# A change to a kernel

A Trainium2 kernel in Tile for eight cores. Each change is traced through the code before it is run; then its result is given, and at the end why.

## The inputs

From the reference program:

~~~python
D_MODEL = 1024
BATCH = 1
SEQ = 512
DEPTH = 1
D_MIX = D_MODEL
N_HEADS_A = 8
HEAD_DIM_A = 64
D_A = N_HEADS_A * HEAD_DIM_A
N_IDX_HEADS = 8
IDX_DIM = 32
TOPK_MAX = 256
Q_BLOCK = 128
N_HEADS_M = 4
HEAD_DIM_M = 128
D_M = N_HEADS_M * HEAD_DIM_M
CONV_K = 4
CHUNK = 64
N_GROUPS = 4
EXPERTS_PER_GROUP = 8
N_EXPERTS = N_GROUPS * EXPERTS_PER_GROUP
TOP_K_EXPERTS = 2
D_EXPERT = 256
D_PLE = 256
LN_EPS = 1e-5
NEG_BIG = -1e30
DEEPNORM_ALPHA = (2.0 * DEPTH) ** 0.25
DEEPNORM_BETA = (8.0 * DEPTH) ** -0.25
IN_SPLITS = (D_A, D_A, D_A, N_IDX_HEADS * IDX_DIM, IDX_DIM, N_IDX_HEADS, D_M, D_M, D_M, D_M, N_HEADS_M, N_HEADS_M)
D_IN_PROJ = 3 * D_A + N_IDX_HEADS * IDX_DIM + IDX_DIM + N_IDX_HEADS + 4 * D_M + 2 * N_HEADS_M
kernel_name = 'hymba_dsa_mlstm_hiermoe_deepnorm'
~~~

The reference program's inputs, by name, type and shape, before any split over the cores:

~~~text
x: bfloat16 [1, 512, 1024]
p: bfloat16 [1, 1, 512, 256]
w_in: bfloat16 [1, 1024, 3888]
b_igate: bfloat16 [1, 4]
b_fgate: bfloat16 [1, 4]
conv_w: bfloat16 [1, 4, 1024]
conv_b: bfloat16 [1, 1024]
gn_w: bfloat16 [1, 512]
w_out: bfloat16 [1, 1024, 1024]
ln1_g: bfloat16 [1, 1024]
ln1_b: bfloat16 [1, 1024]
router_group_w: bfloat16 [1, 1024, 4]
router_group_b: bfloat16 [1, 4]
router_expert_w: bfloat16 [1, 1024, 32]
router_expert_b: bfloat16 [1, 32]
expert_w_gate: bfloat16 [1, 32, 1024, 256]
expert_w_up: bfloat16 [1, 32, 1024, 256]
expert_w_down: bfloat16 [1, 32, 256, 1024]
ln2_g: bfloat16 [1, 1024]
ln2_b: bfloat16 [1, 1024]
ple_gate_w: bfloat16 [1, 1024, 1024]
ple_proj_w: bfloat16 [1, 256, 1024]
~~~

## The kernel

This version passes the check below. Parts that the changes do not touch are left out, as marked.

~~~python
import numpy as np
from concourse import mybir, bass
AF = mybir.ActivationFunctionType
OP = mybir.AluOpType
AX = mybir.AxisListType
F32 = mybir.dt.float32
I32 = mybir.dt.int32
BF = mybir.dt.bfloat16
G8 = [list(range(8))]
CORES = ("core_a", "core_b", "hbm")
BIG = float(2.0 ** 100)
ALPHA = float(2.0 ** 0.25)
EPS = 1e-5
GONE = -3.0e38
CAP = 128
def input_shard_spec():
    return {
        "x": (None, CORES, None),
        "p": (None, None, CORES, None),
        "gn_w": (None, CORES),
        "b_igate": (None, ("core_a", "core_b")),
        "b_fgate": (None, ("core_a", "core_b")),
        "expert_w_gate": (None, CORES, None, None),
        "expert_w_up": (None, CORES, None, None),
        "expert_w_down": (None, CORES, None, None),
    }
def _tables():
    import ml_dtypes
    bf = ml_dtypes.bfloat16
    i128 = np.arange(128)
    i512 = np.arange(512)
    caus = np.zeros((8, 128, 256), np.float32)
    for c in range(8):
        for h in range(2):
            rows = c * 64 + np.arange(64)
            keys = h * 256 + np.arange(256)
            caus[c, h * 64:(h + 1) * 64] = np.where(keys[None, :] <= rows[:, None], 0.0, -BIG)
    up = (i128[:, None] <= i128[None, :]).astype(np.float32)
    ii = np.zeros((128, 128), np.float32)
    for h in range(2):
        for g in range(2):
            ii[g * 64 + np.arange(64), h * 64 + np.arange(64)] = 1.0
    low = np.zeros((128, 128), np.float32)
    low[np.arange(64), 64 + np.arange(64)] = 1.0
    dmask = np.where(up > 0, 0.0, -BIG)
    iota = np.broadcast_to(1.0 + i128[None, :], (128, 128))
    half = (i128[:, None] < 64)
    tb = np.concatenate([up, np.ones((128, 384)), ii, low, dmask, iota, ii * half, ii * (1 - half)], axis=1)
    slopes = 2.0 ** (-np.arange(1, 9))
    kpos = np.broadcast_to(i512[None, None, :], (1, 8, 512)).astype(np.float32)
    qslope = np.broadcast_to(slopes[None, :, None], (1, 8, 64)).astype(np.float32)
    return dict(caus=caus.astype(bf), tb=tb.astype(bf), kpos=kpos, qslope=qslope,
                tf=np.concatenate([np.eye(128), 0.5 * ii, up], axis=1).astype(np.float32),
                eyeb=np.eye(128).astype(bf))
def kernel(tc, ins, outs):
    nc = tc.nc
    PE, V, S, P, SY = nc.tensor, nc.vector, nc.scalar, nc.gpsimd, nc.sync
    out = outs[0]
    T = {k: nc.inline_tensor(np.ascontiguousarray(v), name="tab_" + k) for k, v in _tables().items()}
    x_d = ins["x"][0]
    w_d = ins["w_in"][0].rearrange("(k p) n -> p k n", p=128)
    tags = {"xg": "vg", "xgT": "xT", "ysd": "kg", "fin": "vg", "wpg": "woutm", "ye": "wT", "Gm": "wtm", "Gc": "wm",
            "Sm": "tok", "u2": "qk", "yr": "widx", "wouta": "widx", "x1": "kf", "u1": "qf", "x2": "xo", "u1T": "wqk"}
    with tc.sbuf_pool(name="c", bufs=1) as C, tc.sbuf_pool(name="w", bufs=2) as W, \
            tc.psum_pool(name="ps", bufs=8) as PS, \
            nc.allow_non_contiguous_dma(reason="small per-head columns"):
        def ps(name="ps", dt=F32):
            return PS.tile([128, 512 if dt == F32 else 1024], dt, name=name, tag="ps")
        def ct(shape, dt, name):
            return C.tile(shape, dt, name=name, tag=tags.get(name, name))
        def big(name):
            return W.tile([128, 512], F32, name=name, tag="big", bufs=4)
        def bass_bf(ap):
            return ap.bitcast(BF)[0:1, 0:1]
        def gate(dst, src):
            P.tensor_copy(dst, src)
        def ld(dst, src, eng=None):
            (eng or SY).dma_start(out=dst, in_=src)
# ... lines 79 to 82 left out
        xo = ct([64, 1024], BF, "xo")
        ld(xo[:], x_d[:, :])
        widx = ct([128, 8, 256], BF, "widx")
# ... lines 86 to 92 left out
        kg = ct([128, 8, 512], F32, "kg")
# ... lines 94 to 96 left out
        epsc = ct([128, 1], F32, "epsc")
# ... lines 98 to 103 left out
        tok = ct([128, 4, 260], F32, "tok")
        P.memset(tok[:, :, 0:1], 1.0)
        zrow = ct([1, 512], F32, "zrow")
# ... lines 107 to 112 left out
        ET = mybir.EngineType
        with tc.manual_schedule(engines={ET.PE, ET.Activation, ET.DVE, ET.Pool, ET.SP}):
# ... lines 115 to 117 left out
            def hold(src):
                ld(bar[0:1, len(holds):len(holds) + 1], src)
                holds.append(src)
# ... lines 121 to 152 left out
            def cols2(lo, c, off, n):
                return w_d[:, :, lo:lo + 2 * c].rearrange("p k (a c) -> p k a c", a=2)[:, :, :, bass.ds(off, n)]
# ... lines 155 to 171 left out
            tb = ct([128, 1280], BF, "tb")
# ... lines 173 to 217 left out
            cb2 = ct([128, 256], BF, "cb2")
            P.tensor_scalar(cb2[:], caus[:], -BIG, None, OP.add)
            w0 = ct([128, 256], F32, "w0")
            state = [0, sc0]
            def topk(n):
                for r in range(state[0], state[0] + n):
                    cur = state[1]
                    V.max(srt[:, 1 + 8 * r:9 + 8 * r], cur[:])
                    if r < 15:
                        nxt = sc1 if r % 2 == 0 else w0
                        V.match_replace(nxt[:], srt[:, 1 + 8 * r:9 + 8 * r], cur[:], GONE)
                        state[1] = nxt
                state[0] += n
            def xk(k):
                return xT[:, k, :]
# ... lines 233 to 263 left out
            def warm(n):
                scr = ps("scr")
                for _ in range(n):
                    PE.matmul(scr[:], eyeb[:], xT[:, 0, :], start=True, stop=True)
            def att_qk(j, i):
                if i == 0:
                    sps[j] = ps("att")
                PE.matmul(sps[j][i * 64:(i + 1) * 64, :], qr[:, 2 * j + i, :], kg[:, 2 * j + i, :], start=True,
                          stop=False, skip_group_check=True)
            cvs, taps = [], {}
            def conv(i):
                zp = zps[i]
                cv = big("cv")
                cvs.append(cv)
                S.activation(cv[:], zp[:], AF.Identity, bias=cw[:, i, 4:5], scale=cw[:, i, 3:4])
                taps[i] = []
                for j in range(1, 4):
                    tap = W.tile([128, 512], F32, name="tap", tag="pr", bufs=4)
                    taps[i].append(tap)
                    S.activation(tap[:, 0:512 - j], zp[:, 0:512 - j], AF.Identity, scale=cw[:, i, 3 - j:4 - j])
                    if (i, j) < (1, 2):
                        conv_add(i, j)
            def conv_add(i, j):
                P.tensor_add(cvs[i][:, j:], cvs[i][:, j:], taps[i][j - 1][:, 0:512 - j])
# ... lines 288 to 331 left out
            V.tensor_tensor_scan(mrow[0:1, :], arow_p[0:1, :], zrow[:], 0.0, OP.max, OP.max)
# ... lines 333 to 340 left out
            hold(bass_bf(qr[0:1, 0, 0:1]))
# ... lines 342 to 373 left out
            for b in range(4):
                n = 512 - b * 128
                D = big("D")
# ... lines 377 to 383 left out
            att_qk(2, 0)
            att_qk(2, 1)
            att_qk(3, 0)
            att_qk(3, 1)
            colp = ps()
# ... lines 389 to 395 left out
            gnh = ct([128, 64], F32, "gnh")
            P.tensor_scalar(gnh[:], gnb[:], 0.5, None, OP.mult)
            P.tensor_scalar(fl[:], fl[:], float(128.0 ** 0.5), None, OP.mult)
            P.tensor_scalar(so[:], so[:], 1.0, None, OP.add)
            P.tensor_mul(so[:], so[:], gnh[:].unsqueeze(1).to_broadcast([128, 4, 64]))
# ... lines 401 to 405 left out
            for b in range(4):
                if b % 2 == 0:
                    hp2 = ps("hp2")
                hp = hp2[:, (b % 2) * 256:(b % 2) * 256 + 129]
# ... lines 410 to 412 left out
            for b in range(4):
                S.activation(dn[:, b:b + 1], hps[b][:, 0:1], AF.Abs)
                S.activation(junk[:], hps[b][:, 1:129], AF.Square, accum_out=gs[:, b:b + 1])
            P.tensor_sub(fl[:], fl[:], dn[:])
            S.activation(fl[:], fl[:], AF.Relu)
            P.tensor_add(dn[:], dn[:], fl[:])
            P.tensor_mul(dn[:], dn[:], dn[:])
            P.tensor_scalar(dn[:], dn[:], 128.0 * EPS, None, OP.mult)
            P.tensor_add(dn[:], dn[:], gs[:])
            S.activation(dn[:], dn[:], AF.Ln, scale=1.0 / 128)
            S.activation(dn[:], dn[:], AF.Exp, scale=-0.5)
# ... lines 424 to 434 left out
            V.tensor_tensor_scan(w0[:], eqm[:], eqm[:], 0.0, OP.add, OP.max)
# ... lines 436 to 441 left out
            V.scalar_tensor_tensor(w0[:], w0[:], rr[:], eqm[:], OP.is_le, OP.mult)
            V.tensor_add(w0[:], w0[:], gtm[:])
            mk = ct([128, 256], BF, "mk")
            V.scalar_tensor_tensor(mk[:], w0[:], BIG, cb2[:], OP.mult, OP.add)
            prs, dgs, pTs, yas, sts = {}, {}, {}, {}, {}
            def att_m(j):
                sp = sps[j]
                for f in range(2):
                    PE.matmul(sp[:, f * 256:(f + 1) * 256], tb[:, 1024 + f * 128:1152 + f * 128], mk[:],
                              start=False, stop=True, skip_group_check=True)
            def att_a(j):
                sp = sps[j]
                st = sts[j] = W.tile([128, 4], F32, name="st", bufs=4)
                V.reduce_max(st[:, 0:1], sp[:], axis=AX.X, negate=True)
                pr = prs[j] = W.tile([128, 512], F32, name="pr", tag="pr", bufs=4)
                S.activation(pr[:], sp[:], AF.Exp, bias=st[:, 0:1], accum_out=st[:, 1:2])
            def att_n(j):
                st = sts[j]
                V.reciprocal(st[:, 1:2], st[:, 1:2])
                dg = dgs[j] = W.tile([128, 128], F32, name="dg", bufs=3)
                V.tensor_scalar(dg[:], eye, st[:, 1:2], None, OP.mult)
            def att_b(j):
                pt = ps()
                for s in range(4):
                    PE.matmul(pt[:, s * 128:(s + 1) * 128], prs[j][:, s * 128:(s + 1) * 128], dgs[j][:], start=True, stop=True)
                pT = pTs[j] = big("pT")
                if j % 2:
                    V.tensor_copy(pT[:], pt[:])
                else:
                    S.copy(pT[:], pt[:])
            def att_c(j):
                op = ps()
                for i in range(2):
                    for s in range(4):
                        PE.matmul(op[i * 64:(i + 1) * 64, 0:64], vg[:, 2 * j + i, s, :],
                                  pTs[j][:, s * 128 + i * 64:s * 128 + (i + 1) * 64], start=(s == 0), stop=(s == 3))
                ya = yas[j] = W.tile([128, 2, 64], BF, name="ya", bufs=4)
                S.copy(ya[:, 0, :], op[:, 0:64])
                V.tensor_sub(ya[:, 1, :], op[:, 0:64], ya[:, 0, :])
            def att_d(j):
                for l in range(2):
                    for n in range(2):
                        PE.matmul(mx[n * 64:(n + 1) * 64, :], yas[j][:, l, :], wouta[:, j, n * 512:(n + 1) * 512],
                                  start=(j == 0 and l == 0), stop=(j == 3 and l == 1))
            def mix_m(js):
                for j in js:
                    for l in range(2):
                        for n in range(2):
                            PE.matmul(mx[n * 64:(n + 1) * 64, :], ymr[:, j, l, :], woutm[:, j, n * 512:(n + 1) * 512],
                                      start=False, stop=False)
            for j in range(4):
                att_m(j)
            warm(4)
            att_a(0)
            att_a(1)
            att_n(0)
            att_a(2)
            att_n(1)
            att_a(3)
            att_b(0)
            yt = ps()
            for b in range(4):
                S.mul(ym[:, b, :], hps[b][:, 65:129], dn[:, b:b + 1])
                P.tensor_mul(ym[:, b, :], ym[:, b, :], so[:, b, :])
                PE.transpose(yt[0:64, b * 128:(b + 1) * 128], ym[:, b, :], eye)
            att_n(2)
            att_b(1)
            yst = ct([64, 8, 2, 64], BF, "yst")
            ytv = yt[0:64, :].rearrange("p (S t) -> p S t", S=8)
            S.copy(yst[:, :, 0, :], ytv)
            V.tensor_sub(yst[:, :, 1, :], ytv, yst[:, :, 0, :])
            ymr = ct([128, 4, 2, 64], BF, "ymr")
            with tc.collective(replica_groups=G8, shared_outs=[ymr[:]], sems=1) as cc:
                inc = cc.remote_dma_broadcast_einops(ymr[:].rearrange("p j l t -> p j (l t)"), yst[:].rearrange("p S l t -> p S (l t)").rearrange_multi_partition("(j q) S f -> j q S f", q=16),
                                                     remote_sem=cc.sems[0], rearrange="R j q S f -> S (R q) j f")
                cc.wait_inc(cc.sems[0], inc, acquire=[ymr[:]])
            att_n(3)
# ... lines 519 to 521 left out
            mx = ps("mx")
            att_d(0)
            att_b(3)
            att_c(2)
            att_d(1)
            att_c(3)
            att_d(2)
            gf = ct([128, 2, 8], F32, "gf")
            P.tensor_copy(gf[:], gbc[:])
            rwg = ct([128, 2, 8, 36], F32, "rwg")
            for i in range(2):
                P.tensor_mul(rwg[:, i], rwb[:], gf[:, i, :].unsqueeze(2).to_broadcast([128, 8, 36]))
# ... lines 534 to 537 left out
            rcs = ct([64, 72], F32, "rcs")
            V.tensor_copy(rcs[:, 0:36], rcp[0:64, 0:36])
            V.tensor_add(rcs[:, 36:72], rcp[0:64, 36:72], rbb[:])
            mix_m(range(4))
            att_d(3)
            hold(ymr[0:1, 0, 0, 0:1])
# ... lines 544 to 548 left out
        def ln_stats(stats_src, mv):
            ls = W.tile([128, 2, 6], F32, name="ls")
            for i, s_ in enumerate(stats_src):
                V.bn_stats(ls[:, i, :], s_)
            V.bn_aggr(mv[:, 0:2], ls[:, 0:len(stats_src), :])
            V.scalar_tensor_tensor(mv[:, 1:2], mv[:, 0:1], mv[:, 0:1], mv[:, 1:2], OP.mult, OP.add)
            pp = ps()
            PE.matmul(pp[:, 0:2], pair, mv[:, 0:2], start=True, stop=True)
            V.tensor_copy(mv[:, 2:4], pp[:, 0:2])
            V.scalar_tensor_tensor(mv[:, 4:5], mv[:, 2:3], mv[:, 2:3], mv[:, 3:4], OP.mult, OP.subtract)
            S.activation(mv[:, 5:6], mv[:, 4:5], AF.Ln, bias=epsc[:], scale=-1.0)
            S.activation(mv[:, 5:6], mv[:, 5:6], AF.Exp, scale=-0.5)
        u1 = ct([128, 512], F32, "u1")
        V.scalar_tensor_tensor(u1[:], xh[:], ALPHA, mx[:], OP.mult, OP.add)
        mv1 = ct([128, 8], F32, "mv1")
        ln_stats([u1[:]], mv1)
        u1p = ps()
        for j in range(4):
            PE.transpose(u1p[:, j * 128:(j + 1) * 128], u1[:, j * 128:(j + 1) * 128], eye)
        u1T = ct([128, 4, 2, 64], F32, "u1T")
        S.copy(u1T[:], u1p[:].rearrange("p (j n t) -> p j n t", j=4, n=2))
        rl_ = ps()
        for n in range(2):
            for j in range(4):
                PE.matmul(rl_[0:64, 0:36], u1T[:, j, n, :], rwg[:, 0, n * 4 + j, :], start=(n == 0 and j == 0),
                          stop=(n == 1 and j == 3))
        x1 = ct([128, 512], F32, "x1")
        x1b = ct([128, 512], BF, "x1b")
        V.scalar_tensor_tensor(u1[:], u1[:], mv1[:, 2:3], lnb[:, 0, :], OP.subtract, OP.mult)
        V.scalar_tensor_tensor(x1b[:], u1[:], mv1[:, 5:6], lnb[:, 1, :], OP.mult, OP.add)
        xg = ct([128, 8, 512], BF, "xg")
        with tc.collective(replica_groups=G8, shared_outs=[xg[:]], sems=1) as cc:
            inc = cc.remote_dma_broadcast_einops(xg[:], x1b[:].rearrange_multi_partition("(j q) f -> j q f", q=16),
                                                 remote_sem=cc.sems[0], repeat="R j q f -> S (R q) j f")
            cc.wait_inc(cc.sems[0], inc, acquire=[xg[:]])
        lg = ct([64, 36], F32, "lg")
        nmu = ct([64, 1], F32, "nmu")
        V.tensor_scalar(nmu[:], mv1[0:64, 2:3], -1.0, None, OP.mult)
        V.scalar_tensor_tensor(lg[:], rcs[:, 0:36], nmu[:], rl_[0:64, 0:36], OP.mult, OP.add)
        V.scalar_tensor_tensor(lg[:], lg[:], mv1[0:64, 5:6], rcs[:, 36:72], OP.mult, OP.add)
        gpad = ct([64, 16], F32, "gpad")
        epad = ct([64, 40], F32, "epad")
        P.memset(gpad[:], GONE)
        P.memset(epad[:], GONE)
        sm = ct([64, 16], F32, "sm")
        r8 = ct([64, 16], F32, "r8")
        P.memset(r8[:], GONE)
        V.reduce_max(r8[:, 0:1], lg[:, 0:4], axis=AX.X)
        V.tensor_copy(gpad[:, 0:4], lg[:, 0:4])
        V.tensor_scalar(sm[:, 0:1], r8[:, 0:1], -1.0, None, OP.mult)
        ge = ct([64, 4], F32, "ge")
        S.activation(ge[:], lg[:, 0:4], AF.Exp, bias=sm[:, 0:1], accum_out=sm[:, 1:2])
        gm = ct([64, 16], F32, "gm")
        V.match_replace(gm[:], r8[:, 0:8], gpad[:], BIG)
        V.tensor_scalar(gm[:, 0:4], gm[:, 0:4], BIG, -BIG, OP.is_lt, OP.mult)
        V.tensor_add(epad[:, 0:32].rearrange("p (g e) -> p g e", g=4), lg[:, 4:36].rearrange("p (g e) -> p g e", g=4),
                     gm[:, 0:4].unsqueeze(2).to_broadcast([64, 4, 8]))
        m8e = ct([64, 8], F32, "m8e")
        V.max(m8e[:], epad[:])
        V.tensor_copy(r8[:, 8:10], m8e[:, 0:2])
        V.tensor_scalar(sm[:, 2:3], m8e[:, 0:1], -1.0, None, OP.mult)
        es = ct([64, 40], F32, "es")
        V.match_replace(es[:], r8[:, 8:16], epad[:], BIG)
        ee = ct([64, 32], F32, "ee")
        S.activation(ee[:], epad[:, 0:32], AF.Exp, bias=sm[:, 2:3])
        V.scalar_tensor_tensor(ee[:], es[:, 0:32], BIG, ee[:], OP.is_equal, OP.mult, accum_out=sm[:, 3:4])
        V.tensor_mul(sm[:, 4:5], sm[:, 3:4], sm[:, 1:2])
        V.reciprocal(sm[:, 4:5], sm[:, 4:5])
        cb = ct([64, 32], F32, "cb")
        V.tensor_scalar(cb[:], ee[:], sm[:, 4:5], None, OP.mult)
        V.scalar_tensor_tensor(x1[:], u1[:], mv1[:, 5:6], lnb[:, 1, :], OP.mult, OP.add)
        cmb = ct([128, 4, 4], F32, "cmb")
        with tc.collective(replica_groups=G8, shared_outs=[cmb[:]], sems=1) as cc:
            inc = cc.remote_dma_broadcast_einops(cmb[:], cb[:].rearrange_multi_partition("(j q) e -> j q e", q=16),
                                                 remote_sem=cc.sems[0], rearrange="R j q (S e) -> S (R q) j e")
            cc.wait_inc(cc.sems[0], inc, acquire=[cmb[:]])
# ... lines 625 to 627 left out
        wpg = ct([128, 8, 1024], BF, "wpg")
# ... lines 629 to 647 left out
        def expert_pass(p, ysd):
# ... lines 649 to 669 left out
            def smt(e):
                tp_ = ps("tp", BF)
                for b in range(4):
                    PE.transpose(tp_[:, b * 128:(b + 1) * 128], Gc[:, b, e, :], eyeb[:])
                V.tensor_copy(Sm[:, e], tp_[:, 0:512].rearrange("p (b t) -> p b t", b=4))
# ... lines 675 to 677 left out
            for e in range(4):
# ... lines 679 to 683 left out
                sg = W.tile([128, 2 * CAP], F32, name="sg")
                S.activation(sg[:], hu[:, 0:2 * CAP], AF.Silu)
                hT = W.tile([128, 2, CAP], BF, name="hT", bufs=4)
# ... lines 687 to 690 left out
            def down(e):
                for n in range(2):
                    yp = ps()
                    for f in range(2):
                        PE.matmul(yp[:], hTs[e][:, f, :], wed[:, e, f, n * 512:(n + 1) * 512], start=(f == 0), stop=(f == 1))
                    if n:
                        S.copy(ye[:, e, n * 512:(n + 1) * 512], yp[:])
                    else:
                        V.tensor_copy(ye[:, e, n * 512:(n + 1) * 512], yp[:])
# ... lines 700 to 716 left out
        ysd = ct([128, 8, 512], BF, "ysd")
        expert_pass(0, ysd)
        nmax = nc.values_load(cmax[0:1, 0:1], min_val=0, max_val=512)
        def more(p):
            with tc.If(nmax > p * CAP):
                expert_pass(p, ysd)
                if (p + 1) * CAP < 512:
                    more(p + 1)
        more(1)
        yr = ct([128, 8, 512], BF, "yr")
        with tc.collective(replica_groups=G8, shared_outs=[yr[:]], sems=1) as cc:
# ... lines 728 to 735 left out
        pj = ps()
# ... lines 737 to 739 left out
        ysum = ps()
        for R in range(8):
            PE.matmul(ysum[:], eyeb[:], yr[:, R, :], start=(R == 0), stop=(R == 7))
        u2 = ct([128, 512], F32, "u2")
        V.scalar_tensor_tensor(u2[:], x1[:], ALPHA, ysum[:], OP.mult, OP.add)
        mv2 = ct([128, 8], F32, "mv2")
        ln_stats([u2[:]], mv2)
        x2 = ct([128, 512], F32, "x2")
        x2b = ct([128, 512], BF, "x2b")
        V.scalar_tensor_tensor(u2[:], u2[:], mv2[:, 2:3], lnb[:, 2, :], OP.subtract, OP.mult)
        V.scalar_tensor_tensor(x2b[:], u2[:], mv2[:, 5:6], lnb[:, 3, :], OP.mult, OP.add)
# ... lines 751 to 753 left out
        x2T = ct([128, 4, 2, 64], BF, "x2T")
        V.tensor_copy(x2T[:], x2p[:, 0:512].rearrange("p (j n t) -> p j n t", j=4, n=2))
        V.scalar_tensor_tensor(x2[:], u2[:], mv2[:, 5:6], lnb[:, 3, :], OP.mult, OP.add)
        gt = ps()
        for kn in range(2):
            for j in range(4):
                for n in range(2):
                    PE.matmul(gt[n * 64:(n + 1) * 64, :], x2T[:, j, kn, :], wpg[:, kn * 4 + j, n * 512:(n + 1) * 512],
                              start=(kn == 0 and j == 0), stop=(kn == 1 and j == 3))
        sgm = big("sgm")
        S.activation(sgm[:], gt[:], AF.Sigmoid)
        V.tensor_mul(sgm[:], sgm[:], pj[:])
        fo = ct([128, 512], BF, "fo")
        V.tensor_add(fo[:], sgm[:], x2[:])
        fin = ct([128, 8, 512], BF, "fin")
        with tc.collective(replica_groups=G8, shared_outs=[fin[:]], sems=1) as cc:
            inc = cc.remote_dma_broadcast_einops(fin[:], fo[:], remote_sem=cc.sems[0], repeat="R p f -> S p R f")
            cc.wait_inc(cc.sems[0], inc, acquire=[fin[:]])
        for n in range(2):
            ld(out[0][:, n * 512:(n + 1) * 512].rearrange("(r p) f -> p r f", p=64), fin[n * 64:(n + 1) * 64, :, :],
               eng=(SY if n else S))
~~~

## The check

Each version is built for the chip and then run in the instruction-level simulator with its race detector on. The run must end, and the outputs must be finite and agree with the reference within bounds. A version can fail by a data race, a semaphore race, a deadlock, NaN or inf, wrong values, a read of memory that it has not written, or a refusal by the build. The simulator fills memory that was never written with NaN and refuses most reads of bytes that still belong to an earlier tile. Tile gives a tile its slot at its first write; tiles of one tag take their slots in the order in which the code first writes them, while other ready work may be reordered; a deadlock over slots is found when the kernel is built. The race detector takes semaphore waits and drains, with what follows from them, as order. Queue order serves between TensorE's matmuls and transposes, except in the row-tile case below; on another engine it does not order a compute instruction's write after an earlier compute instruction's read, whatever the distance. It also counts as data races, when nothing orders them, two engines on one PSUM bank and 32-partition quadrant, reads included; two matmuls from different row tiles of one tiling mode into one bank and quadrant; and two Pool instructions in which different Q7 cores both read or both write the same 16 partitions, the cores being counted from each operand's start partition. A wait on an engine's compute instruction covers its earlier compute instructions. Most reads of SBUF or PSUM bytes last written under another tensor's name are refused, padding included.

## Change 1, to the kernel above

~~~diff
--- before.py
+++ after.py
@@ -45,7 +45,7 @@
     dmask = np.where(up > 0, 0.0, -BIG)
     iota = np.broadcast_to(1.0 + i128[None, :], (128, 128))
     half = (i128[:, None] < 64)
-    tb = np.concatenate([up, np.ones((128, 384)), ii, low, dmask, iota, ii * half, ii * (1 - half)], axis=1)
+    tb = np.concatenate([up, np.ones((128, 384)), ii, low, dmask, iota, ii * half, ii * (1 - half), BIG * ii * half, BIG * ii * (1 - half)], axis=1)
     slopes = 2.0 ** (-np.arange(1, 9))
     kpos = np.broadcast_to(i512[None, None, :], (1, 8, 512)).astype(np.float32)
     qslope = np.broadcast_to(slopes[None, :, None], (1, 8, 64)).astype(np.float32)
@@ -59,8 +59,8 @@
     T = {k: nc.inline_tensor(np.ascontiguousarray(v), name="tab_" + k) for k, v in _tables().items()}
     x_d = ins["x"][0]
     w_d = ins["w_in"][0].rearrange("(k p) n -> p k n", p=128)
-    tags = {"xg": "vg", "xgT": "xT", "ysd": "kg", "fin": "vg", "wpg": "woutm", "ye": "wT", "Gm": "wtm", "Gc": "wm",
-            "Sm": "tok", "u2": "qk", "yr": "widx", "wouta": "widx", "x1": "kf", "u1": "qf", "x2": "xo", "u1T": "wqk"}
+    tags = {"xg": "vg", "xgT": "xT", "ysd": "kg", "fin0": "vg", "fin1": "wtm", "wpg": "woutm", "ye": "wT", "Gm": "wtm", "Gc": "wm",
+            "Sm": "tok", "u2": "qk", "yr": "widx", "wouta": "widx", "x1": "kf", "u1": "qf", "x2": "qf", "u1T": "xo"}
     with tc.sbuf_pool(name="c", bufs=1) as C, tc.sbuf_pool(name="w", bufs=2) as W, \
             tc.psum_pool(name="ps", bufs=8) as PS, \
             nc.allow_non_contiguous_dma(reason="small per-head columns"):
@@ -103,6 +103,8 @@
         V.memset(srt[:, 0:1], BIG)
         tok = ct([128, 4, 260], F32, "tok")
         P.memset(tok[:, :, 0:1], 1.0)
+        mhalf = ct([128, 4], F32, "mhalf")
+        P.memset(mhalf[:], -0.5)
         zrow = ct([1, 512], F32, "zrow")
         P.memset(zrow[:], 0.0)
         mrow = ct([128, 512], F32, "mrow")
@@ -169,7 +171,7 @@
             eye, pair, upf = tf[:, 0:128], tf[:, 128:256], tf[:, 256:384]
             ld(kg[64:65, :, :], T["kpos"][:, :, :])
             ld(qr[64:65, :, :], T["qslope"][:, :, :])
-            tb = ct([128, 1280], BF, "tb")
+            tb = ct([128, 1536], BF, "tb")
             ld(tb[:], T["tb"][:, :])
             upo, onesb, ii, low = tb[:, 0:512], tb[:, 128:256], tb[:, 512:640], tb[:, 640:768]
             dmask, iota = tb[:, 768:896], tb[:, 896:1024]
@@ -215,8 +217,6 @@
                         V.scalar_tensor_tensor(acc[:], rl[:, i * 256:(i + 1) * 256], wsel[:, h:h + 1],
                                                caus[:] if h == 0 else acc[:], OP.mult, OP.add)
             V.tensor_add(sc0[:], sc0[:], sc1[:])
-            cb2 = ct([128, 256], BF, "cb2")
-            P.tensor_scalar(cb2[:], caus[:], -BIG, None, OP.add)
             w0 = ct([128, 256], F32, "w0")
             state = [0, sc0]
             def topk(n):
@@ -270,6 +270,10 @@
                     sps[j] = ps("att")
                 PE.matmul(sps[j][i * 64:(i + 1) * 64, :], qr[:, 2 * j + i, :], kg[:, 2 * j + i, :], start=True,
                           stop=False, skip_group_check=True)
+            def att_m(j, src, col):
+                for f in range(2):
+                    PE.matmul(sps[j][:, f * 256:(f + 1) * 256], tb[:, col + f * 128:col + 128 + f * 128], src[:],
+                              start=False, stop=True, skip_group_check=True)
             cvs, taps = [], {}
             def conv(i):
                 zp = zps[i]
@@ -329,6 +333,8 @@
             S.preload_act_table_set("natural_log_exp_and_others")
             att_qk(1, 0)
             att_qk(1, 1)
+            att_qk(2, 0)
+            att_qk(2, 1)
             V.tensor_tensor_scan(mrow[0:1, :], arow_p[0:1, :], zrow[:], 0.0, OP.max, OP.max)
             topk(5)
             P.tensor_scalar(nvb[:], nvb[:], -1.0 / 128, None, OP.mult)
@@ -338,6 +344,10 @@
             with tc.collective(replica_groups=G8, shared_outs=[vg[:]], sems=1) as cc:
                 i2 = cc.remote_dma_broadcast_einops(vg[:], tok[:, :, 195:259], remote_sem=cc.sems[0], repeat="R p b c -> S p R b c")
                 cc.wait_inc(cc.sems[0], i2, acquire=[vg[:]])
+            gnh = ct([128, 64], F32, "gnh")
+            P.tensor_scalar(gnh[:], gnb[:], float(0.5 * 128.0 ** 0.5), None, OP.mult)
+            P.tensor_scalar(so[:], so[:], 1.0, None, OP.add)
+            P.tensor_mul(so[:], so[:], gnh[:].unsqueeze(1).to_broadcast([128, 4, 64]))
             hold(bass_bf(qr[0:1, 0, 0:1]))
             wouta = ct([128, 4, 1024], BF, "wouta")
             ld(wouta[:], ins["w_out"][0][0:512, :].rearrange("(r p) n -> p r n", p=128))
@@ -381,10 +391,10 @@
                 PE.matmul(sp[:, 0:n], qk[:, 1, b * 128:(b + 1) * 128], qk[:, 0, b * 128:], start=True, stop=True)
                 S.copy(wT[:, b, b * 128:], sp[:, 0:n])
                 P.tensor_mul(wT[:, b, b * 128:], wT[:, b, b * 128:], D[:, 0:n])
-            att_qk(2, 0)
-            att_qk(2, 1)
             att_qk(3, 0)
             att_qk(3, 1)
+            for j in range(4):
+                att_m(j, caus, 1024)
             colp = ps()
             for b in range(4):
                 PE.matmul(colp[:, b:b + 1], mrow[:, b * 128:(b + 1) * 128], onef[:, 0:1], start=True, stop=True)
@@ -393,34 +403,28 @@
             P.tensor_sub(fl[:], cols[:, 0:4], ig[:])
             P.tensor_sub(fl[:], fl[:], cols[:, 4:8])
             S.activation(fl[:], fl[:], AF.Exp)
-            gnh = ct([128, 64], F32, "gnh")
-            P.tensor_scalar(gnh[:], gnb[:], 0.5, None, OP.mult)
             P.tensor_scalar(fl[:], fl[:], float(128.0 ** 0.5), None, OP.mult)
-            P.tensor_scalar(so[:], so[:], 1.0, None, OP.add)
-            P.tensor_mul(so[:], so[:], gnh[:].unsqueeze(1).to_broadcast([128, 4, 64]))
             ym = ct([128, 4, 64], F32, "ym")
             dn = ct([128, 4], F32, "dn")
             gs = ct([128, 4], F32, "gs")
             junk = ct([128, 128], F32, "junk")
             hps = []
-            for b in range(4):
-                if b % 2 == 0:
-                    hp2 = ps("hp2")
-                hp = hp2[:, (b % 2) * 256:(b % 2) * 256 + 129]
+            def hmm(b):
+                if b != 1:
+                    hmm.bank = ps("hp2")
+                hp = hmm.bank[:, (b % 2) * 256:(b % 2) * 256 + 129]
                 hps.append(hp)
                 for s in range(b + 1):
                     PE.matmul(hp[:, 0:129], wT[:, s, b * 128:(b + 1) * 128], tok[:, s, 0:129], start=(s == 0), stop=(s == b))
-            for b in range(4):
-                S.activation(dn[:, b:b + 1], hps[b][:, 0:1], AF.Abs)
+            def hsq(b):
                 S.activation(junk[:], hps[b][:, 1:129], AF.Square, accum_out=gs[:, b:b + 1])
-            P.tensor_sub(fl[:], fl[:], dn[:])
-            S.activation(fl[:], fl[:], AF.Relu)
-            P.tensor_add(dn[:], dn[:], fl[:])
-            P.tensor_mul(dn[:], dn[:], dn[:])
-            P.tensor_scalar(dn[:], dn[:], 128.0 * EPS, None, OP.mult)
-            P.tensor_add(dn[:], dn[:], gs[:])
-            S.activation(dn[:], dn[:], AF.Ln, scale=1.0 / 128)
-            S.activation(dn[:], dn[:], AF.Exp, scale=-0.5)
+            def hden(b):
+                V.scalar_tensor_tensor(dn[:, b:b + 1], hps[b][:, 0:1], -1.0, hps[b][:, 0:1], OP.mult, OP.max)
+            hmm(0)
+            hmm(1)
+            hmm(2)
+            for b in range(3):
+                hsq(b)
             srev = ct([64, 129], F32, "srev")
             V.tensor_copy(srev[:], srt[64:128, 128::-1])
             V.tensor_tensor(srev[:], srev[:], srt[0:64, 0:129], OP.min)
@@ -432,34 +436,28 @@
             cnt = ct([128, 2], BF, "cnt")
             V.tensor_scalar(eqm[:], sc0[:], thr[:], None, OP.is_equal, OP.add, accum_out=cnt[:, 1:2])
             V.tensor_scalar(gtm[:], sc0[:], thr[:], None, OP.is_gt, OP.add, accum_out=cnt[:, 0:1])
-            V.tensor_tensor_scan(w0[:], eqm[:], eqm[:], 0.0, OP.add, OP.max)
             oth_c = ct([128, 2], F32, "oth_c")
             V.tensor_copy(oth_c[0:64, :], cnt[64:128, :])
             V.tensor_copy(oth_c[64:128, :], cnt[0:64, :])
             rr = ct([128, 1], F32, "rr")
             V.scalar_tensor_tensor(rr[:], oth_c[:, 1:2], hm[:], oth_c[:, 0:1], OP.mult, OP.subtract)
             V.scalar_tensor_tensor(rr[:], rr[:], 128.0, cnt[:, 0:1], OP.add, OP.subtract)
+            V.tensor_tensor_scan(w0[:], eqm[:], eqm[:], 0.0, OP.add, OP.max)
             V.scalar_tensor_tensor(w0[:], w0[:], rr[:], eqm[:], OP.is_le, OP.mult)
-            V.tensor_add(w0[:], w0[:], gtm[:])
             mk = ct([128, 256], BF, "mk")
-            V.scalar_tensor_tensor(mk[:], w0[:], BIG, cb2[:], OP.mult, OP.add)
+            V.scalar_tensor_tensor(mk[:], w0[:], -1.0, gtm[:], OP.add, OP.add)
             prs, dgs, pTs, yas, sts = {}, {}, {}, {}, {}
-            def att_m(j):
-                sp = sps[j]
-                for f in range(2):
-                    PE.matmul(sp[:, f * 256:(f + 1) * 256], tb[:, 1024 + f * 128:1152 + f * 128], mk[:],
-                              start=False, stop=True, skip_group_check=True)
-            def att_a(j):
-                sp = sps[j]
+            def att_r(j):
                 st = sts[j] = W.tile([128, 4], F32, name="st", bufs=4)
-                V.reduce_max(st[:, 0:1], sp[:], axis=AX.X, negate=True)
+                V.reduce_max(st[:, 0:1], sps[j][:], axis=AX.X, negate=True)
+            def att_e(j):
                 pr = prs[j] = W.tile([128, 512], F32, name="pr", tag="pr", bufs=4)
-                S.activation(pr[:], sp[:], AF.Exp, bias=st[:, 0:1], accum_out=st[:, 1:2])
+                S.activation(pr[:], sps[j][:], AF.Exp, bias=sts[j][:, 0:1], accum_out=sts[j][:, 1:2])
             def att_n(j):
                 st = sts[j]
                 V.reciprocal(st[:, 1:2], st[:, 1:2])
                 dg = dgs[j] = W.tile([128, 128], F32, name="dg", bufs=3)
-                V.tensor_scalar(dg[:], eye, st[:, 1:2], None, OP.mult)
+                P.tensor_scalar(dg[:], eye, st[:, 1:2], None, OP.mult)
             def att_b(j):
                 pt = ps()
                 for s in range(4):
@@ -489,139 +487,158 @@
                         for n in range(2):
                             PE.matmul(mx[n * 64:(n + 1) * 64, :], ymr[:, j, l, :], woutm[:, j, n * 512:(n + 1) * 512],
                                       start=False, stop=False)
-            for j in range(4):
-                att_m(j)
-            warm(4)
-            att_a(0)
-            att_a(1)
-            att_n(0)
-            att_a(2)
-            att_n(1)
-            att_a(3)
-            att_b(0)
-            yt = ps()
-            for b in range(4):
-                S.mul(ym[:, b, :], hps[b][:, 65:129], dn[:, b:b + 1])
-                P.tensor_mul(ym[:, b, :], ym[:, b, :], so[:, b, :])
-                PE.transpose(yt[0:64, b * 128:(b + 1) * 128], ym[:, b, :], eye)
-            att_n(2)
-            att_b(1)
             yst = ct([64, 8, 2, 64], BF, "yst")
-            ytv = yt[0:64, :].rearrange("p (S t) -> p S t", S=8)
-            S.copy(yst[:, :, 0, :], ytv)
-            V.tensor_sub(yst[:, :, 1, :], ytv, yst[:, :, 0, :])
             ymr = ct([128, 4, 2, 64], BF, "ymr")
             with tc.collective(replica_groups=G8, shared_outs=[ymr[:]], sems=1) as cc:
+                att_m(0, mk, 1280)
+                for b in range(3):
+                    hden(b)
+                att_r(0)
+                att_e(0)
+                att_m(1, mk, 1280)
+                att_r(1)
+                hmm(3)
+                att_e(1)
+                hsq(3)
+                att_m(2, mk, 1280)
+                att_m(3, mk, 1280)
+                hden(3)
+                att_r(2)
+                V.tensor_tensor(dn[:], dn[:], fl[:], OP.max)
+                V.scalar_tensor_tensor(dn[:], dn[:], 128.0 * EPS, dn[:], OP.mult, OP.mult)
+                V.tensor_add(dn[:], dn[:], gs[:])
+                P.tensor_tensor(dn[:], dn[:], mhalf[:], OP.pow)
+                att_e(2)
+                att_n(0)
+                att_n(1)
+                att_r(3)
+                att_b(0)
+                yt = ps()
+                for b in range(4):
+                    V.scalar_tensor_tensor(ym[:, b, :], hps[b][:, 65:129], dn[:, b:b + 1], so[:, b, :], OP.mult, OP.mult)
+                for b in range(4):
+                    PE.transpose(yt[0:64, b * 128:(b + 1) * 128], ym[:, b, :], eye)
+                att_e(3)
+                att_n(2)
+                att_b(1)
+                ytv = yt[0:64, :].rearrange("p (S t) -> p S t", S=8)
+                S.copy(yst[:, :, 0, :], ytv)
+                V.tensor_sub(yst[:, :, 1, :], ytv, yst[:, :, 0, :])
                 inc = cc.remote_dma_broadcast_einops(ymr[:].rearrange("p j l t -> p j (l t)"), yst[:].rearrange("p S l t -> p S (l t)").rearrange_multi_partition("(j q) S f -> j q S f", q=16),
                                                      remote_sem=cc.sems[0], rearrange="R j q S f -> S (R q) j f")
+                att_n(3)
+                gf = ct([128, 2, 8], F32, "gf")
+                P.tensor_copy(gf[:], gbc[:])
+                rwg = ct([128, 2, 8, 36], F32, "rwg")
+                for i in range(2):
+                    P.tensor_mul(rwg[:, i], rwb[:], gf[:, i, :].unsqueeze(2).to_broadcast([128, 8, 36]))
                 cc.wait_inc(cc.sems[0], inc, acquire=[ymr[:]])
-            att_n(3)
             att_c(0)
             att_b(2)
             att_c(1)
             mx = ps("mx")
             att_d(0)
             att_b(3)
+            att_d(1)
             att_c(2)
-            att_d(1)
             att_c(3)
             att_d(2)
-            gf = ct([128, 2, 8], F32, "gf")
-            P.tensor_copy(gf[:], gbc[:])
-            rwg = ct([128, 2, 8, 36], F32, "rwg")
-            for i in range(2):
-                P.tensor_mul(rwg[:, i], rwb[:], gf[:, i, :].unsqueeze(2).to_broadcast([128, 8, 36]))
             rcp = ps()
             for i in range(2):
                 for k in range(8):
                     PE.matmul(rcp[0:64, i * 36:(i + 1) * 36], onef[:, 0:64], rwg[:, i, k, :], start=(k == 0), stop=(k == 7))
-            rcs = ct([64, 72], F32, "rcs")
-            V.tensor_copy(rcs[:, 0:36], rcp[0:64, 0:36])
-            V.tensor_add(rcs[:, 36:72], rcp[0:64, 36:72], rbb[:])
             mix_m(range(4))
             att_d(3)
+            rcs = ct([64, 72], F32, "rcs")
+            S.copy(rcs[:, 0:36], rcp[0:64, 0:36])
+            V.tensor_add(rcs[:, 36:72], rcp[0:64, 36:72], rbb[:])
             hold(ymr[0:1, 0, 0, 0:1])
             for e in range(4):
                 ld(wgu[:, e, :, 256:512], ins["expert_w_up"][0, e].rearrange("(k p) f -> p k f", p=128))
             wed = ct([128, 4, 2, 1024], BF, "wed")
             for e in range(4):
                 ld(wed[:, e], ins["expert_w_down"][0, e].rearrange("(k p) f -> p k f", p=128))
-        def ln_stats(stats_src, mv):
-            ls = W.tile([128, 2, 6], F32, name="ls")
-            for i, s_ in enumerate(stats_src):
-                V.bn_stats(ls[:, i, :], s_)
-            V.bn_aggr(mv[:, 0:2], ls[:, 0:len(stats_src), :])
-            V.scalar_tensor_tensor(mv[:, 1:2], mv[:, 0:1], mv[:, 0:1], mv[:, 1:2], OP.mult, OP.add)
-            pp = ps()
-            PE.matmul(pp[:, 0:2], pair, mv[:, 0:2], start=True, stop=True)
-            V.tensor_copy(mv[:, 2:4], pp[:, 0:2])
-            V.scalar_tensor_tensor(mv[:, 4:5], mv[:, 2:3], mv[:, 2:3], mv[:, 3:4], OP.mult, OP.subtract)
-            S.activation(mv[:, 5:6], mv[:, 4:5], AF.Ln, bias=epsc[:], scale=-1.0)
-            S.activation(mv[:, 5:6], mv[:, 5:6], AF.Exp, scale=-0.5)
-        u1 = ct([128, 512], F32, "u1")
-        V.scalar_tensor_tensor(u1[:], xh[:], ALPHA, mx[:], OP.mult, OP.add)
-        mv1 = ct([128, 8], F32, "mv1")
-        ln_stats([u1[:]], mv1)
-        u1p = ps()
-        for j in range(4):
-            PE.transpose(u1p[:, j * 128:(j + 1) * 128], u1[:, j * 128:(j + 1) * 128], eye)
-        u1T = ct([128, 4, 2, 64], F32, "u1T")
-        S.copy(u1T[:], u1p[:].rearrange("p (j n t) -> p j n t", j=4, n=2))
-        rl_ = ps()
-        for n in range(2):
+            def ln_stats(u, xin, mxp, mv):
+                for i in range(2):
+                    c = slice(i * 256, (i + 1) * 256)
+                    V.scalar_tensor_tensor(u[:, c], xin[:, c], ALPHA, mxp[:, c], OP.mult, OP.add, accum_out=mv[:, i:i + 1])
+                    sq = W.tile([128, 256], F32, name="sg")
+                    S.activation(sq[:], u[:, c], AF.Square, accum_out=mv[:, 2 + i:3 + i])
+            def ln_rest(mv):
+                pp = ps()
+                PE.matmul(pp[:, 0:4], pair, mv[:, 0:4], start=True, stop=True)
+                V.reduce_sum(mv[:, 4:6], pp[:, 0:4].rearrange("p (a i) -> p a i", a=2), axis=AX.X)
+                V.scalar_tensor_tensor(mv[:, 6:7], mv[:, 4:5], mv[:, 4:5], mv[:, 5:6], OP.mult, OP.subtract)
+                P.tensor_scalar(mv[:, 6:7], mv[:, 6:7], -1.0, EPS, OP.mult, OP.add)
+                P.tensor_tensor(mv[:, 7:8], mv[:, 6:7], mhalf[:, 0:1], OP.pow)
+            u1 = ct([128, 512], F32, "u1")
+            mv1 = ct([128, 8], F32, "mv1")
+            ln_stats(u1, xh, mx, mv1)
+            u1p = ps()
             for j in range(4):
-                PE.matmul(rl_[0:64, 0:36], u1T[:, j, n, :], rwg[:, 0, n * 4 + j, :], start=(n == 0 and j == 0),
-                          stop=(n == 1 and j == 3))
-        x1 = ct([128, 512], F32, "x1")
-        x1b = ct([128, 512], BF, "x1b")
-        V.scalar_tensor_tensor(u1[:], u1[:], mv1[:, 2:3], lnb[:, 0, :], OP.subtract, OP.mult)
-        V.scalar_tensor_tensor(x1b[:], u1[:], mv1[:, 5:6], lnb[:, 1, :], OP.mult, OP.add)
-        xg = ct([128, 8, 512], BF, "xg")
-        with tc.collective(replica_groups=G8, shared_outs=[xg[:]], sems=1) as cc:
-            inc = cc.remote_dma_broadcast_einops(xg[:], x1b[:].rearrange_multi_partition("(j q) f -> j q f", q=16),
-                                                 remote_sem=cc.sems[0], repeat="R j q f -> S (R q) j f")
-            cc.wait_inc(cc.sems[0], inc, acquire=[xg[:]])
-        lg = ct([64, 36], F32, "lg")
-        nmu = ct([64, 1], F32, "nmu")
-        V.tensor_scalar(nmu[:], mv1[0:64, 2:3], -1.0, None, OP.mult)
-        V.scalar_tensor_tensor(lg[:], rcs[:, 0:36], nmu[:], rl_[0:64, 0:36], OP.mult, OP.add)
-        V.scalar_tensor_tensor(lg[:], lg[:], mv1[0:64, 5:6], rcs[:, 36:72], OP.mult, OP.add)
-        gpad = ct([64, 16], F32, "gpad")
-        epad = ct([64, 40], F32, "epad")
-        P.memset(gpad[:], GONE)
-        P.memset(epad[:], GONE)
-        sm = ct([64, 16], F32, "sm")
-        r8 = ct([64, 16], F32, "r8")
-        P.memset(r8[:], GONE)
-        V.reduce_max(r8[:, 0:1], lg[:, 0:4], axis=AX.X)
-        V.tensor_copy(gpad[:, 0:4], lg[:, 0:4])
-        V.tensor_scalar(sm[:, 0:1], r8[:, 0:1], -1.0, None, OP.mult)
-        ge = ct([64, 4], F32, "ge")
-        S.activation(ge[:], lg[:, 0:4], AF.Exp, bias=sm[:, 0:1], accum_out=sm[:, 1:2])
-        gm = ct([64, 16], F32, "gm")
-        V.match_replace(gm[:], r8[:, 0:8], gpad[:], BIG)
-        V.tensor_scalar(gm[:, 0:4], gm[:, 0:4], BIG, -BIG, OP.is_lt, OP.mult)
-        V.tensor_add(epad[:, 0:32].rearrange("p (g e) -> p g e", g=4), lg[:, 4:36].rearrange("p (g e) -> p g e", g=4),
-                     gm[:, 0:4].unsqueeze(2).to_broadcast([64, 4, 8]))
-        m8e = ct([64, 8], F32, "m8e")
-        V.max(m8e[:], epad[:])
-        V.tensor_copy(r8[:, 8:10], m8e[:, 0:2])
-        V.tensor_scalar(sm[:, 2:3], m8e[:, 0:1], -1.0, None, OP.mult)
-        es = ct([64, 40], F32, "es")
-        V.match_replace(es[:], r8[:, 8:16], epad[:], BIG)
-        ee = ct([64, 32], F32, "ee")
-        S.activation(ee[:], epad[:, 0:32], AF.Exp, bias=sm[:, 2:3])
-        V.scalar_tensor_tensor(ee[:], es[:, 0:32], BIG, ee[:], OP.is_equal, OP.mult, accum_out=sm[:, 3:4])
-        V.tensor_mul(sm[:, 4:5], sm[:, 3:4], sm[:, 1:2])
-        V.reciprocal(sm[:, 4:5], sm[:, 4:5])
-        cb = ct([64, 32], F32, "cb")
-        V.tensor_scalar(cb[:], ee[:], sm[:, 4:5], None, OP.mult)
-        V.scalar_tensor_tensor(x1[:], u1[:], mv1[:, 5:6], lnb[:, 1, :], OP.mult, OP.add)
-        cmb = ct([128, 4, 4], F32, "cmb")
-        with tc.collective(replica_groups=G8, shared_outs=[cmb[:]], sems=1) as cc:
-            inc = cc.remote_dma_broadcast_einops(cmb[:], cb[:].rearrange_multi_partition("(j q) e -> j q e", q=16),
-                                                 remote_sem=cc.sems[0], rearrange="R j q (S e) -> S (R q) j e")
-            cc.wait_inc(cc.sems[0], inc, acquire=[cmb[:]])
+                PE.transpose(u1p[:, j * 128:(j + 1) * 128], u1[:, j * 128:(j + 1) * 128], eye)
+            ln_rest(mv1)
+            u1T = ct([128, 4, 2, 64], F32, "u1T")
+            u1v = u1p[:].rearrange("p (j n t) -> p j n t", j=4, n=2)
+            for i in range(2):
+                S.copy(u1T[:, 2 * i:2 * i + 2], u1v[:, 2 * i:2 * i + 2])
+            rl_ = ps()
+            for j in range(4):
+                for n in range(2):
+                    PE.matmul(rl_[0:64, 0:36], u1T[:, j, n, :], rwg[:, 0, n * 4 + j, :], start=(n == 0 and j == 0),
+                              stop=(n == 1 and j == 3))
+            warm(16)
+            x1 = ct([128, 512], F32, "x1")
+            x1b = ct([128, 512], BF, "x1b")
+            V.scalar_tensor_tensor(u1[:], u1[:], mv1[:, 4:5], lnb[:, 0, :], OP.subtract, OP.mult)
+            V.scalar_tensor_tensor(x1b[:], u1[:], mv1[:, 7:8], lnb[:, 1, :], OP.mult, OP.add)
+            xg = ct([128, 8, 512], BF, "xg")
+            with tc.collective(replica_groups=G8, shared_outs=[xg[:]], sems=1) as cc:
+                inc = cc.remote_dma_broadcast_einops(xg[:], x1b[:].rearrange_multi_partition("(j q) f -> j q f", q=16),
+                                                     remote_sem=cc.sems[0], repeat="R j q f -> S (R q) j f")
+                cc.wait_inc(cc.sems[0], inc, acquire=[xg[:]])
+            lg = ct([64, 36], F32, "lg")
+            nmu = ct([64, 1], F32, "nmu")
+            V.tensor_scalar(nmu[:], mv1[0:64, 4:5], -1.0, None, OP.mult)
+            V.scalar_tensor_tensor(lg[:], rcs[:, 0:36], nmu[:], rl_[0:64, 0:36], OP.mult, OP.add)
+            V.scalar_tensor_tensor(lg[:], lg[:], mv1[0:64, 7:8], rcs[:, 36:72], OP.mult, OP.add)
+            gpad = ct([64, 16], F32, "gpad")
+            epad = ct([64, 40], F32, "epad")
+            P.memset(gpad[:], GONE)
+            P.memset(epad[:], GONE)
+            sm = ct([64, 16], F32, "sm")
+            r8 = ct([64, 16], F32, "r8")
+            P.memset(r8[:], GONE)
+            V.reduce_max(r8[:, 0:1], lg[:, 0:4], axis=AX.X)
+            V.tensor_copy(gpad[:, 0:4], lg[:, 0:4])
+            V.tensor_scalar(sm[:, 0:1], r8[:, 0:1], -1.0, None, OP.mult)
+            ge = ct([64, 4], F32, "ge")
+            S.activation(ge[:], lg[:, 0:4], AF.Exp, bias=sm[:, 0:1], accum_out=sm[:, 1:2])
+            gm = ct([64, 16], F32, "gm")
+            V.match_replace(gm[:], r8[:, 0:8], gpad[:], BIG)
+            V.tensor_scalar(gm[:, 0:4], gm[:, 0:4], BIG, -BIG, OP.is_lt, OP.mult)
+            V.tensor_add(epad[:, 0:32].rearrange("p (g e) -> p g e", g=4), lg[:, 4:36].rearrange("p (g e) -> p g e", g=4),
+                         gm[:, 0:4].unsqueeze(2).to_broadcast([64, 4, 8]))
+            m8e = ct([64, 8], F32, "m8e")
+            V.max(m8e[:], epad[:])
+            V.tensor_copy(r8[:, 8:10], m8e[:, 0:2])
+            V.tensor_scalar(sm[:, 2:3], m8e[:, 0:1], -1.0, None, OP.mult)
+            es = ct([64, 40], F32, "es")
+            V.match_replace(es[:], r8[:, 8:16], epad[:], BIG)
+            ee = ct([64, 32], F32, "ee")
+            S.activation(ee[:], epad[:, 0:32], AF.Exp, bias=sm[:, 2:3])
+            V.scalar_tensor_tensor(ee[:], es[:, 0:32], BIG, ee[:], OP.is_equal, OP.mult, accum_out=sm[:, 3:4])
+            V.tensor_mul(sm[:, 4:5], sm[:, 3:4], sm[:, 1:2])
+            V.reciprocal(sm[:, 4:5], sm[:, 4:5])
+            cb = ct([64, 32], F32, "cb")
+            V.tensor_scalar(cb[:], ee[:], sm[:, 4:5], None, OP.mult)
+            V.scalar_tensor_tensor(x1[:], u1[:], mv1[:, 7:8], lnb[:, 1, :], OP.mult, OP.add)
+            S.preload_act_table_set("silu_and_others")
+            cmb = ct([128, 4, 4], F32, "cmb")
+            with tc.collective(replica_groups=G8, shared_outs=[cmb[:]], sems=1) as cc:
+                inc = cc.remote_dma_broadcast_einops(cmb[:], cb[:].rearrange_multi_partition("(j q) e -> j q e", q=16),
+                                                     remote_sem=cc.sems[0], rearrange="R j q (S e) -> S (R q) j e")
+                cc.wait_inc(cc.sems[0], inc, acquire=[cmb[:]])
         wpp = ct([128, 2, 1024], BF, "wpp")
         gate(wpp[0:1, 0, 0:1], xg[0:1, 0, 0:1])
         ld(wpp[:], ins["ple_proj_w"][0].rearrange("(k p) n -> p k n", p=128))
@@ -741,34 +758,40 @@
         for R in range(8):
             PE.matmul(ysum[:], eyeb[:], yr[:, R, :], start=(R == 0), stop=(R == 7))
         u2 = ct([128, 512], F32, "u2")
-        V.scalar_tensor_tensor(u2[:], x1[:], ALPHA, ysum[:], OP.mult, OP.add)
         mv2 = ct([128, 8], F32, "mv2")
-        ln_stats([u2[:]], mv2)
+        ln_stats(u2, x1, ysum, mv2)
+        ln_rest(mv2)
         x2 = ct([128, 512], F32, "x2")
         x2b = ct([128, 512], BF, "x2b")
-        V.scalar_tensor_tensor(u2[:], u2[:], mv2[:, 2:3], lnb[:, 2, :], OP.subtract, OP.mult)
-        V.scalar_tensor_tensor(x2b[:], u2[:], mv2[:, 5:6], lnb[:, 3, :], OP.mult, OP.add)
+        V.scalar_tensor_tensor(u2[:], u2[:], mv2[:, 4:5], lnb[:, 2, :], OP.subtract, OP.mult)
+        V.scalar_tensor_tensor(x2b[:], u2[:], mv2[:, 7:8], lnb[:, 3, :], OP.mult, OP.add)
         x2p = ps("x2p", BF)
         for j in range(4):
             PE.transpose(x2p[:, j * 128:(j + 1) * 128], x2b[:, j * 128:(j + 1) * 128], eyeb[:])
         x2T = ct([128, 4, 2, 64], BF, "x2T")
         V.tensor_copy(x2T[:], x2p[:, 0:512].rearrange("p (j n t) -> p j n t", j=4, n=2))
-        V.scalar_tensor_tensor(x2[:], u2[:], mv2[:, 5:6], lnb[:, 3, :], OP.mult, OP.add)
-        gt = ps()
-        for kn in range(2):
-            for j in range(4):
-                for n in range(2):
-                    PE.matmul(gt[n * 64:(n + 1) * 64, :], x2T[:, j, kn, :], wpg[:, kn * 4 + j, n * 512:(n + 1) * 512],
-                              start=(kn == 0 and j == 0), stop=(kn == 1 and j == 3))
-        sgm = big("sgm")
-        S.activation(sgm[:], gt[:], AF.Sigmoid)
-        V.tensor_mul(sgm[:], sgm[:], pj[:])
-        fo = ct([128, 512], BF, "fo")
-        V.tensor_add(fo[:], sgm[:], x2[:])
-        fin = ct([128, 8, 512], BF, "fin")
-        with tc.collective(replica_groups=G8, shared_outs=[fin[:]], sems=1) as cc:
-            inc = cc.remote_dma_broadcast_einops(fin[:], fo[:], remote_sem=cc.sems[0], repeat="R p f -> S p R f")
-            cc.wait_inc(cc.sems[0], inc, acquire=[fin[:]])
-        for n in range(2):
-            ld(out[0][:, n * 512:(n + 1) * 512].rearrange("(r p) f -> p r f", p=64), fin[n * 64:(n + 1) * 64, :, :],
-               eng=(SY if n else S))
+        V.scalar_tensor_tensor(x2[:], u2[:], mv2[:, 7:8], lnb[:, 3, :], OP.mult, OP.add)
+        gts = [ps(), ps()]
+        fos = [ct([128, 256], BF, "fo0"), ct([128, 256], BF, "fo1")]
+        fins = [ct([128, 8, 256], BF, "fin0"), ct([128, 8, 256], BF, "fin1")]
+        with tc.collective(replica_groups=G8, shared_outs=[f[:] for f in fins], sems=2) as cc:
+            incs = []
+            for i in range(2):
+                c = slice(i * 256, (i + 1) * 256)
+                for kn in range(2):
+                    for j in range(4):
+                        for n in range(2):
+                            PE.matmul(gts[i][n * 64:(n + 1) * 64, 0:256], x2T[:, j, kn, :],
+                                      wpg[:, kn * 4 + j, n * 512 + i * 256:n * 512 + (i + 1) * 256],
+                                      start=(kn == 0 and j == 0), stop=(kn == 1 and j == 3))
+                sgm = W.tile([128, 256], F32, name="sg")
+                S.activation(sgm[:], gts[i][:, 0:256], AF.Sigmoid)
+                V.tensor_mul(sgm[:], sgm[:], pj[:, c])
+                V.tensor_add(fos[i][:], sgm[:], x2[:, c])
+                incs.append(cc.remote_dma_broadcast_einops(fins[i][:], fos[i][:], remote_sem=cc.sems[i], repeat="R p f -> S p R f"))
+            for i in range(2):
+                cc.wait_inc(cc.sems[i], incs[i], acquire=[fins[i][:]])
+        for i in range(2):
+            for n in range(2):
+                ld(out[0][:, n * 512 + i * 256:n * 512 + (i + 1) * 256].rearrange("(r p) f -> p r f", p=64),
+                   fins[i][n * 64:(n + 1) * 64, :, :], eng=(SY if n else S))
~~~

### Trace

1. The hunks in order.
 - `_tables`: `tb` gains two 128-column blocks, `BIG * ii * half` and `BIG * ii * (1 - half)`. The `tf=` line is not in the diff.
 - `tags`: `fin` becomes `fin0` (vg) and `fin1` (wtm); `x2` moves to qf, `u1T` to xo.
 - New `mhalf` [128,4] F32; `tb` 1280 to 1536 columns; `cb2` removed.
 - `att_m` moves up and takes a source and a column; `att_qk(2, ·)` is earlier; `caus` is added by matmul before `mk`.
 - `gnh`/`so` work moves up, with sqrt(128) folded into its factor.
 - `hmm`, `hsq`, `hden` replace the hp loops; `dn` uses `OP.max` and `OP.pow`.
 - `mk` becomes w0 - 1 + gtm.
 - `att_a` splits into `att_r` and `att_e`; `dg` moves to Pool; the order changes inside the ymr collective.
 - `ln_stats` becomes two functions using sums; the router moves inside the manual schedule.
 - The tail splits into two 256-column halves with two semaphores.

2. `tb` widths: 128+384+128+128+128+128 = 1024, then two halves end at 1280, and two BIG halves end at 1536. `att_m(j, caus, 1024)` uses columns 1024:1280 and `att_m(j, mk, 1280)` uses 1280:1536. For f=1 the last slice is 1408:1536, inside the tile. In the `c` pool space grows by 512 B for `tb`, less 512 B for `cb2`, plus 16 B of data for `mhalf`; that is small.

3. Is the new mask equal to the old one? Formerly `mk` was w0*BIG + caus - BIG. Now a selected key gives mk = 0, an unselected one -1, and BIG times -1 is -BIG; `caus` adds 0 or -BIG separately. BIG is 2^100, exact in bf16. A selected causal key keeps its qk score, and any other sits near -BIG or -2·BIG, so its Exp is zero. `gtm` and the kept part of `eqm` are disjoint, so no +1 arises. Accumulation uses `start=False` after `att_qk` set the bits with `start=True` on quadrants 0-1 (i=0) and 2-3 (i=1). Values agree.

4. Can the PSUM slots deadlock? `sps` holds four banks by `att_qk(3, 0)`. `colp` takes one and is released after its reads. `hmm(0)` opens a bank, `hmm(1)` shares it at column 256, `hmm(2)` opens a second, for six held. `hmm(3)` opens a third after `att_e(0)` was issued, at column 256. `att_b(0)` and `yt` can reuse the banks of `sps[0]` and `sps[1]`, whose last readers `att_e(0)` and `att_e(1)` come earlier. No wait points forward in the printed order.

5. Slots in SBUF. `dg` has bufs=3: `att_n(3)` takes the slot of j=0, whose reader `att_b(0)` is already issued. `x2` follows `u1` in qf, and the last printed read of `u1` is the `x1` line, before `x2`. `u1T` is 4*2*64*4 = 2048 B per partition, equal to `xo`'s 1024 bf16. `fin0` and `fin1` take 8*256*2 = 4096 B each. Early readers of `xo` and the use of `Gm` are partly left out (lines 79 to 263, and partly left out expert_pass), so their ends are not visible here; Tile orders a reuse of a tag by releases.

6. New operands. `P.tensor_scalar(dg[:], eye, st[:, 1:2], ...)` reads only SBUF. `mhalf` is written by `P.memset` under its own name before both pow users. `pow` on Pool is a matter on which the Trainium skill does not say. `rcs` by `S.copy` from PSUM is allowed.

7. `hden` is `V.scalar_tensor_tensor(dn[:, b:b + 1], hps[b][:, 0:1], -1.0, hps[b][:, 0:1], OP.mult, OP.max)`. Both tensor inputs are in PSUM. The Trainium skill's PSUM page states that a VectorE instruction may take at most one tensor input from PSUM and that with two the second reads as zeros with no error; pointer scalars are exempt, and in1 is not one. On the chip this gives max(-x, 0) instead of |x|. Whether the builder refuses or the simulator models it is not shown. A real fault on the chip, of uncertain outcome in the check.

8. `dn` chain otherwise: fl holds exp·sqrt(128), max(|x|, fl) equals the old dn + Relu(fl - dn). Old: ((128·EPS·d² + gs)/128)^-0.5; new: (128·EPS·d² + gs)^-0.5 with sqrt(128) carried in `gnh`. The scale matches. `gs` is thus a plain sum from `accum_out`, as the old `scale=1.0 / 128` confirms.

9. Layer norm, first call, `u1`. `ln_stats` writes `accum_out=mv[:, i:i + 1]` for two 256-column slices: sums of u. Square with `accum_out=mv[:, 2 + i:3 + i]` gives sums of u². `ln_rest` does `PE.matmul(pp[:, 0:4], pair, mv[:, 0:4], ...)` and `reduce_sum` over i. Partition p then holds pair-weighted sums over 1024 elements.
 What is `pair`? It is `tf[:, 128:256]`, and `tf=np.concatenate([np.eye(128), 0.5 * ii, up]` is unchanged. `ii` has ones at p and its partner 64 away, so the weight is 0.5. Formerly `bn_aggr` gave a mean per half and 0.5 averaged two halves. Now the inputs are raw sums, and 1/1024 would be the mean's weight.
 So mv[:,4] = 0.5·1024·mean = 512·mean, and mv[:,5] = 512·E[u²].

10. Does anything later divide by 512? `V.scalar_tensor_tensor(mv[:, 6:7], mv[:, 4:5], mv[:, 4:5], mv[:, 5:6], OP.mult, OP.subtract)` gives 512²·mean² - 512·E. The Pool line negates and adds EPS: 512·E - 262144·mean² + 1e-5. Then pow -0.5. `u1` subtracts mv[:,4] directly, so 512·mean is subtracted. No scaling appears in `ALPHA`, `lnb` or `accum_out`; step 8 and the combine weights' `accum_out=sm[:, 3:4]` both need a plain sum. The suspicion stands.

11. Size of the effect. For 1024 values of near-zero expected mean and E = 1, mean² is about g²/1024 with g of unit normal size. The bracket is 512 - 256·g², which is negative once |g| exceeds about 1.41, roughly one row in six. A token with g=1 gives 256^-0.5 = 0.0625 instead of about 1; a token with g=2 gives a negative base, and a negative base to the power -0.5 is NaN. With 64 tokens on each core, some negative rows are practically certain. Those NaN rows enter `x1b`, `xg` and the router.

12. Second norm: the same functions on `u2` with the same `pair`, so the same error. The router's `nmu` and `lg` use mv1 columns 4 and 7, also wrong.

13. Tail. `gts[0]` and `gts[1]` are separate banks; each `fins[i]` has its own semaphore `cc.sems[i]` with its own `incs[i]`, and the waits pair one to one. Output slices are n*512 + i*256, covering 0:1024 without overlap. `sg` is 256 F32, as in expert_pass. Nothing here fails on the printed lines.

14. Weighing: the missing divisor in `pair` is certain on every schedule and gives a negative variance, hence NaN before any output comparison. If the simulator's pow stayed finite, values would still be wrong. The two-PSUM `hden` could make the build refuse first, but no printed line shows such a check. The forecast is NaN on the way through the first layer norm.

Verdict before the run: it produces NaN or inf (chance of passing: 4 in 100).

### Result

The version was refused by the build.

~~~text
ValueError: I-679: both tensor inputs of this Vector instruction are in PSUM, and the engine takes the second as zeros. Copy one of them to SBUF first
I-679 was traced at kernel.py:473
~~~

## Trying a fix

Step 7 found this fault: I-679, traced at kernel.py:473, describes `hden`, whose two tensor inputs are both `hps[b][:, 0:1]` in PSUM. One must come from SBUF. Steps 9 and 10 name a second fault, the factor 512 in `ln_rest`, which is mended too.

~~~diff
--- before.py
+++ after.py
@@ -420,5 +420,6 @@
                 S.activation(junk[:], hps[b][:, 1:129], AF.Square, accum_out=gs[:, b:b + 1])
             def hden(b):
-                V.scalar_tensor_tensor(dn[:, b:b + 1], hps[b][:, 0:1], -1.0, hps[b][:, 0:1], OP.mult, OP.max)
+                V.tensor_copy(dn[:, b:b + 1], hps[b][:, 0:1])
+                V.scalar_tensor_tensor(dn[:, b:b + 1], dn[:, b:b + 1], -1.0, hps[b][:, 0:1], OP.mult, OP.max)
             hmm(0)
             hmm(1)
@@ -569,4 +570,5 @@
                 PE.matmul(pp[:, 0:4], pair, mv[:, 0:4], start=True, stop=True)
                 V.reduce_sum(mv[:, 4:6], pp[:, 0:4].rearrange("p (a i) -> p a i", a=2), axis=AX.X)
+                V.tensor_scalar(mv[:, 4:6], mv[:, 4:6], 1.0 / 512, None, OP.mult)
                 V.scalar_tensor_tensor(mv[:, 6:7], mv[:, 4:5], mv[:, 4:5], mv[:, 5:6], OP.mult, OP.subtract)
                 P.tensor_scalar(mv[:, 6:7], mv[:, 6:7], -1.0, EPS, OP.mult, OP.add)
~~~

`hden` now reads one operand from `dn` in SBUF and one from PSUM, and still gives the absolute value. Scaling by 1/512 turns the half sums over 1024 elements into mean and mean square for both norms, and leaves `pair` alone. No tile is added. What remains is what the refusal may have hidden: `pow` on Pool, bank slots in left-out lines with `sps[2]` live earlier, and SBUF space. A pass is somewhat more likely than not. Chance of passing: 64 in 100.

The patched version passed the check.

The run confirms the two edits together; neither ran alone, so it does not prove that the 1/512 line is needed, for which the arithmetic speaks. The patched version was not run on a chip. The patch cures the fault for the check, and `hden` still gives the absolute value on the Vector engine. It gives up no part of the change, at the price of one copy per `hden` call and one scaling per norm.

## Why change 1 failed

The deciding rule is in the message and on the PSUM page of the Trainium skill, and the two agree: a Vector instruction may take at most one tensor input from PSUM. Before the change, `S.activation(dn[:, b:b + 1], hps[b][:, 0:1], AF.Abs)` protected these lines: it has a single tensor input, and ScalarE reads it.

On a chip. The build refuses this version, so no program exists and nothing reaches a chip.

The trace in hindsight. Step 7 found the line and the rule, then left it as "A real fault on the chip, of uncertain outcome in the check". Step 14 ranked it below the norm because "no printed line shows such a check". That assumed that a breach of a stated operand rule would probably get past the build. The printed `hden` line and the PSUM page already settled that the operands were not allowed, and a build refusal comes before any arithmetic. The ranking was the error.

The second fault, steps 9 and 10, stands by arithmetic, and the patched version carries the divisor. No run had the `hden` repair without it, so the NaN forecast was never tested.

Step 11's "practically certain" is an estimate that rests on assumed input statistics.

To carry over. When a Vector instruction has two tensor inputs, check the memory of in0 and in1: both in PSUM is refused at build, even when they are the same column. One of them may be in PSUM, and a pointer scalar does not count. Rank such an operand fault ahead of any numerical fault, since the build comes first.
